# A change to a kernel

A Trainium2 kernel in raw Bass. Each change is traced through the code before it is run; then its result is given, and at the end why.

## The inputs

From the reference program:

~~~python
D_MODEL = 1024
BATCH = 1
SEQ = 1024
DEPTH = 2
DEC_BATCH = 8
DEC_SEQ = 8
PAST_LEN = 1024
PAGE_SIZE = 128
N_EVEN = (DEPTH + 1) // 2
N_ODD = DEPTH // 2
H_A = 8
HD_A = 64
W_A = H_A * HD_A
H_B = 8
BW_B = 64
W_B = H_B * BW_B
CONV_B = 4
C_LRU = 8.0
H_C = 8
CW_C = 128
W_C = H_C * CW_C
CHUNK = 128
D_FF = 3 * D_MODEL
CONV_F = 3
Q_BLOCK = 128
EPS = 1e-6
D_IN_EVEN = 3 * W_A + 2 * W_B
kernel_name = "stickbreak_rglru_chunkmlp_convffn_step"
~~~

The reference program's inputs, by name, type and shape:

~~~text
x_prompt: float32 [1, 1024, 1024]
x_sample: float32 [8, 8, 1024]
cache_k: float32 [1, 80, 128, 8, 64]
cache_v: float32 [1, 80, 128, 8, 64]
state_lru_h: float32 [1, 8, 512]
state_lru_conv: float32 [1, 8, 3, 512]
state_ffn_conv: float32 [2, 8, 2, 3072]
page_table: int32 [8, 8]
g_mix: float32 [2, 1024]
g_ffn: float32 [2, 1024]
w_in_even: float32 [1, 1024, 2560]
g_q: float32 [1, 64]
g_k: float32 [1, 64]
sb_bias: float32 [1, 8]
w_conv_lru: float32 [1, 4, 512]
b_conv_lru: float32 [1, 512]
w_rgate: float32 [1, 8, 64, 64]
b_rgate: float32 [1, 8, 64]
w_igate: float32 [1, 8, 64, 64]
b_igate: float32 [1, 8, 64]
lru_lambda: float32 [1, 8, 64]
w_out_even: float32 [1, 1024, 1024]
w_in_odd: float32 [1, 1024, 2048]
g_v: float32 [1, 1024]
w_spatial: float32 [1, 8, 128, 128]
b_spatial: float32 [1, 8, 128]
w_out_odd: float32 [1, 1024, 1024]
w_gate: float32 [2, 1024, 3072]
w_up: float32 [2, 1024, 3072]
w_ffn_conv: float32 [2, 3, 3072]
b_ffn_conv: float32 [2, 3072]
w_down: float32 [2, 3072, 1024]
~~~

## The kernel

This version passes the check below. Parts that the changes do not touch are left out, as marked.

~~~python
from contextlib import ExitStack
import concourse.bass as bass
from concourse import mybir
F32 = mybir.dt.float32
F32R = mybir.dt.float32r
BF16 = mybir.dt.bfloat16
ACT = mybir.ActivationFunctionType
ALU = mybir.AluOpType
P = 128
D = 1024
KT = D // P
SEQ = 1024
NSEQ, SLEN = 8, 8
NS = NSEQ * SLEN
CH = 364
T = 3 * CH
USED = SEQ + NS
PAGE, PAGES = 128, 8
# ... lines 19 to 59 left out
    def split_hi(self, act, n, half, par, free=None, dst=None):
# ... lines 61 to 88 left out
def dense(pe, bank, pairs, x_ready=None, freed=None):
    last = len(pairs) - 1
    mm = None
    for k, (w_hi, w_lo, x_hi, x_lo) in enumerate(pairs):
        for step, (w, x) in enumerate(((w_hi, x_hi), (w_lo, x_hi), (w_hi, x_lo))):
# ... lines 94 to 101 left out
class Core:
    def __init__(self, nc, ctx, dram):
# ... lines 104 to 109 left out
        self.ones = sb("all_ones", [P, P])
        self.par = sb("params", [P, 76])
        self.w = Weights(nc, ctx)
        self.ps = ctx.enter_context(nc.psum_tensor("psum_all", [P, 8, 512], F32))
# ... lines 114 to 140 left out
def square_slab(weight, col):
    return weight.rearrange("(k p) n -> p k n", p=P)[:, :, bass.ds(col, P)]
class Load:
# ... lines 144 to 147 left out
        self.core, self.row_tiles, self.prow, self.crow, self.hrow, self.sm = core, row_tiles, prow, crow, hrow, sm
# ... lines 149 to 194 left out
    def small_rows(self, pool):
# ... lines 196 to 210 left out
        pool.dma_start(self.core.bias[:, :], dr["sb_bias"].to_broadcast((P, 8))).then_inc(small_in, 16)
    def gpsimd(self, pool):
        core, w, const_ready, masks_ready = self.core, self.core.w, self.const_ready, self.masks_ready
        pool.sem_inc(w.s_lo, 2)
        pool.memset(core.ident[:, :], 0.0).then_inc(const_ready, 1)
        pool.memset(core.ones[:, :], 1.0).then_inc(const_ready, 1)
# ... lines 217 to 236 left out
        core = self.core
# ... lines 238 to 272 left out
        core = self.core
# ... lines 274 to 288 left out
    def scalar(self, act, norm, third_slab):
# ... lines 290 to 312 left out
        for i, t in enumerate((0, 1, 2, 3, 8)):
# ... lines 314 to 321 left out
    def vector(self, dve, norm):
        core, w = self.core, self.core.w
# ... lines 324 to 351 left out
        for i, t in enumerate((4, 5, 6, 7)):
# ... lines 353 to 355 left out
        core, sm, exp_ready = self.core, self.sm, self.exp_ready
# ... lines 357 to 387 left out
class Norm:
    PARTS = ((0, 384), (384, T))
    def __init__(self, core, tag, act_hi, act_lo, sums, roots, diagonals, junk, gain):
        self.core, self.hi, self.lo, self.sums, self.roots = core, act_hi, act_lo, sums, roots
# ... lines 392 to 420 left out
    def roots_act(self, act):
# ... lines 422 to 430 left out
        for c, (a, b) in enumerate(CUT_USED):
            act.wait_ge(self.s_mm, c + 1)
            act.copy(self.core.rb[:, a:b], self.core.ps[:, 6 + c % 2, 0:b - a]).then_inc(self.s_rb, 1)
    def rows_pe(self, pe):
        for c, (a, b) in enumerate(CUT_USED):
            pe.wait_ge(self.s_diagonal, 3 * c + 3)
            out = self.core.ps[:, 6 + c % 2, :]
            if c < 2:
                mm = pe.matmul(out[:, 0:b - a], self.core.ones[:, :], self.diagonals[:, a:b], start=True, stop=True)
            else:
                pe.wait_ge(self.s_rb, 1)
                pe.matmul(out[:, 0:SEQ - a], self.core.ones[:, :], self.diagonals[:, a:SEQ], start=True, stop=True)
                mm = pe.matmul(out[:, SEQ - a:b - a], self.core.ones[0:NS, :], self.diagonals[0:NS, SEQ:b],
# ... lines 444 to 451 left out
SIDE = (
# ... lines 453 to 466 left out
def side_items(step):
    for slot, items in enumerate(SIDE):
        if (step, slot) == (2, 11):
            items += (("input", -1),)
        for kind, which in items:
# ... lines 472 to 474 left out
            if kind == "gain" and (slot == 10) != (step == -1):
# ... lines 476 to 487 left out
            yield slot if step < 3 else 0, kind, which, group
# ... lines 489 to 494 left out
            n = (qb + 1) * P
            if n <= 512:
                units.append((pair, qb, 0, n, True, True, True))
            else:
                units.append((pair, qb, 512, n - 512, True, True, False))
                units.append((pair, qb, 0, 512, False, False, True))
    return units
def cached_items(slot):
    u, part = (slot - 1) // 3, (slot - 1) % 3
    if not 0 <= u < 4:
        return []
    keys = [[("K", 2 * u + a, 2 * c + h) for c in range(4) for h in range(2)] for a in range(2)]
    done = u > 0
    if part == 0:
        split = [("split", "q", 4)] if u == 3 else []
        return keys[0] + [("W", u - 1, h) for h in range(3) if done] + [("Z", 2 * u, 0)] + split
# ... lines 511 to 517 stand in the diff
    return range(len(SIDE) + (step == 3))
def slot_order(step, slot, units):
    per = len(units) // 4
    u = per * step + slot
    first = [("L", u, 0), ("L", u, 1)] if 0 <= u < len(units) else []
    turned = [("T", u - 1, 0), ("T", u - 1, 1)] if u > 0 else []
    opened = [("O", u - 1, 0)] if u > 0 and units[u - 1][5] else []
    items = [(kind, which, group) for s, kind, which, group in side_items(step) if s == slot]
# ... lines 526 to 531 stand in the diff
    def __init__(self, units):
        self.bank, self.before, self.at, self.emptied, self.edges = {}, {}, {}, {}, []
        last, count = {}, dict(lane=0, ring=0, tail=0, dve=0, act=0, filled=0, closed=0)
        edges = 0
        for u in units:
            edges += 2 * (not u[4])
            self.edges.append(edges)
        order = [(step, key) for step in range(-1, 4) for slot in slots_of(step)
                 for key in slot_order(step, slot, units)]
        order += [(3, ("W", 3, h)) for h in (2, 1, 0)]
        for step, key in order:
            kind, n, h = key
            if kind in ("x", "q", "k", "v", "g", "r", "i", "qs", "ks", "vt", "kt"):
                bank = count["lane"] if count["lane"] < 2 * LANES else count["lane"] % LANES
                count["lane"] += 1
            elif kind == "K" and n % 2 == 0 and h in (0, 1, 4, 5):
                bank = 3 + h % 2
            elif kind in ("L", "T", "K", "W", "P") and step == 3:
# ... lines 550 to 558 left out
            elif kind == "Z":
                if n % 2:
                    continue
                for half in range(2):
                    self.bank["Z", n // 2, half] = 3 + half
                    self.before["Z", n // 2, half] = last.get(3 + half)
                    last[3 + half] = ("Z", n // 2, half)
                    self.emptied["Z", n // 2, half] = (("kept_s", n + 2), ("taken_s", n + 2))
# ... lines 567 to 587 left out
def phase_even(core, mix, k_sample, spill):
    core.phase = "_even"
# ... lines 590 to 592 left out
    NU, PER = len(units), len(SIDE)
    KEYS, NEW = PAGES * PAGE, PAGES * PAGE + SLEN
    with ExitStack() as ctx:
# ... lines 596 to 603 left out
        xc, rt, it, at = (spare[:, k, :] for k in range(2, 6))
# ... lines 605 to 614 left out
        xs = sb("xb_sample", [P, NSEQ, 3 + SLEN])
        hf = sb("h0_term", [P, NSEQ])
# ... lines 617 to 621 left out
        wtr_s = spare[:, 0, 0:PAGES * P].rearrange("p (g r) -> p g r", g=PAGES)
        keep_s, take_s = xb[:, 0:NEW], flat(vtok[0][:, :, :])[:, 0:NEW]
        qd = nb[:, 0:4 * NSEQ * 32].rearrange("p (c s r) -> p c s r", c=4, s=NSEQ)
        table = sb("page_table", [1, NSEQ * PAGES], mybir.dt.int64)
        cst = sb("block_constants", [P, 16])
        row_bias = sb("row_bias", [P, 2])
        sel = sb("query_selector", [P, 4, SLEN])
        own = sb("own_blocks", [P, 2, 2])
        zn = sb("new_logits", [P, 4, SLEN])
        vn_odd = sb("v_new_odd", [SLEN, 512])
        softplus_steps = sb("softplus_steps", [P, 8, 4])
        with ExitStack() as proj:
            act_hi = proj.enter_context(nc.sbuf_tensor("in_hi_even", [P, KT, T], F32R))
            act_lo = proj.enter_context(nc.sbuf_tensor("in_lo_even", [P, KT, T], F32R))
        row_tiles = [mix[:, t, 0:D] for t in range(8)] + [flat(take_all)[0:NS, 0:D]]
        small_rows = flat(vtok[0])
        intake = Load(core, row_tiles, small_rows[0:74, 0:P], small_rows[0:24, P:P + 512],
                      small_rows[0:8, P + 512:P + 1024], softplus_steps)
        pages = sb("pages", [P, 4 * 4, T])
        def kp(q, g):
# ... lines 642 to 647 stand in the diff
        row_sums = kst.rearrange("p a t c -> p (a t c)")
        norm = Norm(core, "_even", act_hi, act_lo, row_sums[:, 0:9], row_sums[:, 16:25], flat(vtok[1]),
                    (nb, xb), lambda k: core.g_mix(0, k))
        filled, read_dve, read_act = sem("filled"), sem("read_by_dve"), sem("read_by_act")
        squared, scale_ready, normed, xc_ready, decay_ready, tanh_ready = (sem(n) for n in (
            "squared", "scale_ready", "normed", "xc_ready", "decay_ready", "tanh_ready"))
        m_ready, root_ready, gelu_ready, h_ready, mixed = (sem(n) for n in (
            "m_ready", "root_ready", "gelu_ready", "h_ready", "mixed"))
        bd_in, bd_zero, spilled, k_out0, k_out1, v_out, z_last = (sem(n) for n in (
            "bd_in", "bd_zero", "x_spilled", "k_out_even", "k_out_odd", "v_out", "last_logits_half"))
        kept, taken, scanned, edged, weighted, pv_done, o_out = (sem(n) for n in (
            "kept", "taken", "scanned", "edged", "weighted", "pv_done", "o_out"))
        bias_ready, dve_step, pk_tr, st_ready, stored = (sem(n) for n in (
            "bias_ready", "dve_step", "pk_tr", "st_ready", "stored"))
        tab_in, made, cst_in, bias_in, own_in, sel_ready, qd_ready = (sem(n) for n in (
            "table_in", "made", "cst_in", "bias_in", "own_in", "sel_ready", "qd_ready"))
        new_done, new_read, qk_done, kept_s, taken_s, after_done, w_ready, pv_s, om_ready, fin_done, o_stored = (
            sem(n) for n in ("new_qk_done", "new_read", "qk_done", "kept_s", "taken_s", "after_done", "w_ready",
                             "pv_s", "om_ready", "fin_done", "o_stored"))
        k_in = [sem(f"k_in{q}") for q in range(4)]
        v_in = [sem(f"v_in{a}") for a in range(2)]
        vn_in = [sem(f"vn_in{a}") for a in range(2)]
        k_out = (k_out0, k_out1)
        emptied_by = dict(dve=read_dve, act=read_act, kept=kept, taken=taken, o_out=o_out, st_ready=st_ready,
                          kept_s=kept_s, taken_s=taken_s)
# ... lines 673 to 675 left out
        def bank(key, a, b, rows=P):
# ... lines 677 to 680 left out
        def wait_filled(eng, key):
            eng.wait_ge(filled, banks.at[key])
        def wait_emptied(eng, key):
            for who, count in banks.emptied[key]:
                eng.wait_ge(emptied_by[who], count)
# ... lines 686 to 688 left out
        def _(sp):
# ... lines 690 to 702 left out
            def gates(j):
                if j:
                    wait_filled(sp, ("i", 2, j - 1))
                for g, name in enumerate(("w_rgate", "w_igate")):
# ... lines 707 to 716 left out
            def store_keys(j, chunks):
                cols = slice(j * P, (j + 1) * P)
                for c in chunks:
                    wait_emptied(sp, ("kt", c, j))
                    slot = (3 * j + c) % 2
                    if c < 2:
                        sp.dma_start(k_rows[:, 3 * c:3 * c + 3, cols], kst[:, slot, :, :]).then_inc(k_out[slot], 16)
                    else:
                        sp.dma_start(k_rows[:, 6:8, cols], kst[:, slot, 0:2, :]).then_inc(k_out[slot], 16)
                        sp.dma_start(k_new[:, cols], kst[0:NS, slot, 2, :]).then_inc(k_out[slot], 16)
# ... lines 727 to 731 left out
            k_cache, v_cache = (dr[name][0].rearrange("n t h d -> n t (h d)") for name in ("cache_k", "cache_v"))
            v_rows_new = dr["v_sample"][0].rearrange("s t h d -> s t (h d)")
            number = {}
            def read_number(s, pg):
                number[s, pg] = sp.value_load(table[:, bass.ds(s * PAGES + pg, 1)].bitcast(mybir.dt.int32)[0:1, 0:1],
                                              min_val=0, max_val=k_cache.shape[0] - 1)
            for j in range(4):
                for kind in "kvg" if j else "vg":
                    slab(kind, j)
                if j == 0:
                    sp.dma_start(table[:, :], dr["page_table"].rearrange("(o s) p -> o (s p)", o=1)).then_inc(tab_in, 16)
                    for r in range(16):
                        head = 2 * (r // 4) + r % 2
                        sp.dma_start(row_bias[8 * r:8 * r + 8, 0:1],
                                     dr["sb_bias"][:, head:head + 1].to_broadcast((8, 1))).then_inc(bias_in, 16)
# ... lines 747 to 755 left out
                if j == 2:
                    sp.wait_ge(tab_in, 16)
                    for s in range(4):
                        for pg in range(PAGES):
                            read_number(s, pg)
                elif j == 3:
                    for s in range(4, 6):
                        for pg in range(PAGES):
                            read_number(s, pg)
                store_keys(j, range(3 if j < 3 else 2))
                if j < 3:
                    store_values(j)
            def key_pages(u, half):
                for h in range(2):
                    q = 2 * half + h
                    s = 2 * u + half
                    if u:
                        wait_filled(sp, ("K", s - 2, 6 + h))
                    for g in range(4):
                        pg = 4 * h + g
# ... lines 776 to 793 stand in the diff
            store_keys(3, (2,))
            store_values(3)
            wait_emptied(sp, ("g", 2, 3))
            for u in range(4):
                if u < 3:
                    key_pages(u + 1, 0)
                value_pages(u)
                if u < 3:
                    key_pages(u + 1, 1)
                if u < 2:
                    for pg in range(PAGES):
                        read_number(6 + u, pg)
            sp.wait_ge(st_ready, 1)
            sp.dma_start(dr["lru_h_prompt"][0], st[0:1, :]).then_inc(stored, 16)
            sp.dma_start(dr["lru_h_sample"][0], st[1:9, :]).then_inc(stored, 16)
            sp.dma_start(dr["lru_conv_prompt"][0, 0], st[9:12, :]).then_inc(stored, 16)
            sp.dma_start(dr["lru_conv_sample"][0].rearrange("s j c -> (s j) c"), st[12:36, :]).then_inc(stored, 16)
# ... lines 811 to 819 left out
        def in_order(step, slot):
            return slot_order(step, slot, units)
        @block.tensor
        def _(pe):
# ... lines 824 to 826 left out
            def project(key, middle=None):
# ... lines 828 to 834 left out
                for k in range(KT):
# ... lines 836 to 838 left out
                    for s, (wt, xt) in enumerate(((w.hi, act_hi), (w.lo, act_hi), (w.hi, act_lo))):
# ... lines 840 to 855 left out
            def first_slab():
                for k in range(KT):
                    pe.wait_ge(norm.s_lo, KT + k + 1)
                    col = slice(k * P, (k + 1) * P)
                    for s, (wt, xt) in enumerate(((w.hi, act_hi), (w.lo, act_hi), (w.hi, act_lo))):
# ... lines 861 to 880 left out
            def rows(key):
# ... lines 882 to 887 left out
                for q, (t, m) in enumerate(tiles_of(c)):
# ... lines 889 to 891 left out
            def logits(u):
# ... lines 893 to 895 left out
                for h in range(2):
# ... lines 897 to 899 left out
                    mm = pe.matmul(bank(key, 0, n), mix[b:b + HD, pair, qb * P:(qb + 1) * P],
                                   kt[pair % 2][b:b + HD, lo:lo + n], start=True, stop=not diagonal,
                                   skip_group_check=True)
                    if not diagonal:
                        mm.then_inc(filled, 1)
                if diagonal:
                    for h in range(2):
                        pe.matmul(bank(("L", u, h), n - P, n), core.ident16[:, :], core.unseen[:, :], start=False,
                                  stop=True, skip_group_check=True).then_inc(filled, 1)
# ... lines 909 to 920 left out
            opened = {}
            def values(u):
                pair, qb, lo, n, _, opens, closes = units[u]
                if u % PER == 0:
                    wait_emptied(pe, ("vt", 2, pair))
                if opens:
                    opened[pair, qb] = ("O", u, 0)
                    free(("O", u, 0))
                o = banks.bank[opened[pair, qb]]
                wait_emptied(pe, ("T", u, 0))
                wait_emptied(pe, ("T", u, 1))
                for q in range(n // P):
                    for h in range(2):
                        b = h * HD
                        mm = pe.matmul(core.ps[b:b + HD, o, 0:P], vtok[pair % 2][:, lo // P + q, b:b + HD],
                                       wtr[:, h, q * P:(q + 1) * P], start=opens and q == 0,
                                       stop=closes and q == n // P - 1, skip_group_check=True)
                mm.then_inc(pv_done, 1)
# ... lines 939 to 944 left out
            def cached_keys(s, part):
                key = ("K", s, part)
# ... lines 947 to 949 left out
                if c == 0:
                    pe.wait_ge(k_in[q], 64 * (s // 2 + 1))
                for g in range(4):
                    mm = pe.transpose(bank(key, g * P, (g + 1) * P), kp(q, g)[:, c * P:(c + 1) * P], core.ident[:, :])
                mm.then_inc(filled, 1)
            def cached_logits(s):
                u, a = s // 2, s % 2
                wait_emptied(pe, ("K", s, 6))
                wait_emptied(pe, ("K", s, 7))
                pe.wait_ge(qd_ready, 5)
                for h in range(2) if s < NSEQ - 1 else (1, 0):
                    if a == 0:
                        free(("Z", u, h))
                    if s == NSEQ - 1 and h == 0:
                        mm.then_inc(z_last, 1)
                    for c in range(4):
                        mm = pe.matmul(core.ps[32 * c:32 * c + 32, 3 + h, :], qd[:, c, s, :],
                                       ktr[:, c, h * 512:(h + 1) * 512], start=a == 0, stop=a == 1,
                                       skip_group_check=True)
                mm.then_inc(qk_done, 1)
            def new_logits():
# ... lines 971 to 974 left out
                pe.matmul(new, core.ident[:, :], cst[:, 0:8].unsqueeze(1).to_broadcast((P, 4, 8)),
                          start=True, stop=False, skip_group_check=True)
                for s in range(NSEQ):
                    for c in range(4):
                        mm = pe.matmul(core.ps[32 * c:32 * c + 32, 7, (s // 2) * 8:(s // 2) * 8 + 8], qd[:, c, s, :],
                                       k_sample[:, c, SLEN * s:SLEN * (s + 1)], start=False, stop=s == NSEQ - 1,
                                       skip_group_check=True)
                mm.then_inc(new_done, 1)
            def cached_weights(u, part):
                key = ("W", u, part)
                free(key)
                pe.wait_ge(w_ready, u + 1 + (u == 3 and part == 0))
                if part == 2:
                    mm = pe.transpose(bank(key, 0, P, SLEN), take_s[:, KEYS:NEW], core.ident[:, :])
                else:
                    for g in range(4):
                        pg = 4 * part + g
                        mm = pe.transpose(bank(key, g * P, (g + 1) * P), take_s[:, pg * P:(pg + 1) * P],
                                          core.ident[:, :])
                mm.then_inc(filled, 1)
            def cached_values(u):
                if u:
                    pe.wait_ge(o_stored, u)
                else:
                    pe.wait_ge(new_read, 1)
                wait_emptied(pe, ("W", u, 2))
                for a in range(2):
                    pe.wait_ge(v_in[a], 128 * (u + 1))
                    pe.wait_ge(vn_in[a], 16 * (u + 1))
                    for pg in range(PAGES):
                        for c in range(4):
                            pe.matmul(core.ps[32 * c:32 * c + 32, 7, a * P:(a + 1) * P],
                                      wtr_s[:, pg, 32 * c:32 * c + 32], vp(a, pg)[:, c * P:(c + 1) * P],
                                      start=pg == 0, stop=False, skip_group_check=True)
                    for c in range(4):
# ... lines 1010 to 1033 stand in the diff
                for a in range(2):
                    mm = pe.matmul(core.ps[:, 7, 256 + a * 32:256 + a * 32 + 32], om[:, a, :],
                                   sel[:, :, :].rearrange("p c q -> p (c q)"), start=True, stop=True)
                mm.then_inc(fin_done, 1)
            intake.tensor(pe, first_chunk, first_rest)
            first_slab()
            for step in range(-1, 4):
                for slot in slots_of(step):
                    u = PER * step + slot
                    pending = u > 0 and step < 3
                    for key in in_order(step, slot):
                        kind, which, part = key
                        if kind == "L" and part == 0:
                            logits(which)
                        elif kind == "T" and part == 0 and step == 3:
                            weights(which)
# ... lines 1050 to 1057 left out
                            gate(key)
                        elif kind in ("qs", "ks"):
                            square_sums(key)
                        elif kind in ("vt", "kt"):
                            rows(key)
                        elif kind == "P":
                            states()
                        elif kind == "N":
                            new_logits()
                        elif kind == "K":
                            cached_keys(which, part)
                        elif kind == "Z":
                            cached_logits(which)
                        elif kind == "W":
                            cached_weights(which, part)
                        elif kind == "V":
# ... lines 1074 to 1084 stand in the diff
            intake.scalar(act, norm, lambda act: w.split_hi(act, 2, 1, 0, (filled, 3)))
            def sigmoids(u, by_head):
                pair, _, _, n, _, _, _ = units[u]
                if u == 0:
                    act.wait_ge(bias_ready, 1)
                if u >= 2:
                    wait_filled(act, ("T", u - 2, 1))
                    act.wait_ge(scanned, 2 * u)
                    if not units[u - 1][4]:
                        act.wait_ge(edged, banks.edges[u - 1])
                both = ((keep, -0.125, kept, nbias), (take, 0.125, taken, core.bias))
                for h, (dst, sign, done, bias) in ([(h, k) for h in range(2) for k in both] if by_head else
                                                   [(h, k) for k in both for h in range(2)]):
                    key = ("L", u, h)
                    if dst is keep:
                        wait_filled(act, key)
                    act.activation(dst[u % 2][h][:, 0:n], bank(key, 0, n), ACT.Sigmoid,
                                   scale=sign, bias=bias[:, 2 * pair + h:2 * pair + h + 1]).then_inc(done, 1)
            def transposed(u):
                n = units[u][3]
                wait_filled(act, ("T", u, 0))
                if u:
                    act.wait_ge(pv_done, u)
                act.copy(wtr[:, 0, 0:n], bank(("T", u, 0), 0, n)).then_inc(read_act, 1)
# ... lines 1109 to 1130 left out
            def cached_keys(s, part):
                wait_filled(act, ("K", s, part))
# ... lines 1133 to 1136 left out
                act.copy(ktr[:, part // 2, 0:512], bank(("K", s, part), 0, 512)).then_inc(read_act, 1)
            def cached_sigmoids(u):
                z = core.ps[:, 3:5, :]
                if u:
                    wait_filled(act, ("W", u - 1, 2))
# ... lines 1142 to 1146 left out
                act.activation(keep_s[:, KEYS:NEW], zn[:, u, :], ACT.Sigmoid, scale=-0.125, bias=row_bias[:, 1:2]
                               ).then_inc(kept_s, 1)
                act.activation(take_s[:, KEYS:NEW], zn[:, u, :], ACT.Sigmoid, scale=0.125, bias=row_bias[:, 0:1]
                               ).then_inc(taken_s, 1)
                if u == 3:
                    for h in (1, 0):
                        act.wait_ge(*((z_last, 1) if h else (qk_done, NSEQ)))
                        keys = slice(512 * h, 512 * h + 512)
                        act.activation(keep_s[:, keys], core.ps[:, 3 + h, :], ACT.Sigmoid, scale=-0.125,
                                       bias=row_bias[:, 1:2]).then_inc(kept_s, 1)
                        act.activation(take_s[:, keys], core.ps[:, 3 + h, :], ACT.Sigmoid, scale=0.125,
                                       bias=row_bias[:, 0:1]).then_inc(taken_s, 1)
                    return
                act.wait_ge(qk_done, 2 * u + 2)
                act.activation(keep_s[:, 0:KEYS].rearrange("p (h k) -> p h k", h=2), z, ACT.Sigmoid,
                               scale=-0.125, bias=row_bias[:, 1:2]).then_inc(kept_s, 1)
                act.activation(take_s[:, 0:KEYS].rearrange("p (h k) -> p h k", h=2), z, ACT.Sigmoid,
                               scale=0.125, bias=row_bias[:, 0:1]).then_inc(taken_s, 1)
            def cached_weights(u, part):
                key = ("W", u, part)
                wait_filled(act, key)
                if u:
                    act.wait_ge(pv_s, 2 * u)
                if part == 2:
                    act.copy(wtn, bank(key, 0, P, SLEN)).then_inc(read_act, 1)
                else:
                    act.copy(wtr_s[:, 4 * part:4 * part + 4, :].rearrange("p g r -> p (g r)"), bank(key, 0, 512)
                             ).then_inc(read_act, 1)
            def side(key):
# ... lines 1176 to 1225 left out
                elif kind == "K" and group % 2 == 0:
                    cached_keys(which, group)
                elif kind == "W":
                    cached_weights(which, group)
                elif kind == "sigmoid":
                    cached_sigmoids(which)
            for step in range(-1, 4):
                for slot in slots_of(step):
                    for key in in_order(step, slot):
# ... lines 1235 to 1242 left out
            for part in (2, 1, 0):
                cached_weights(3, part)
        @block.gpsimd
        def _(pool):
# ... lines 1247 to 1272 left out
            for step in range(-1, 4):
                for slot in slots_of(step):
                    for kind, which, part in in_order(step, slot):
# ... lines 1276 to 1281 left out
        def _(dve):
# ... lines 1283 to 1289 left out
            def scan(u, h):
                _, _, _, n, diagonal, _, _ = units[u]
                row = keep[u % 2][h][:, 0:n][:, ::-1]
# ... lines 1293 to 1295 left out
                dve.tensor_tensor_scan(row, row, core.ones[:, 0:1].to_broadcast((P, n)),
                                       1.0 if diagonal else keep[(u - 1) % 2][h][:, 0:1], ALU.mult, ALU.mult
                                       ).then_inc(scanned, 1)
            def transposed(u):
                n = units[u][3]
                wait_filled(dve, ("T", u, 1))
                if u:
                    dve.wait_ge(pv_done, u)
                dve.tensor_copy(wtr[:, 1, 0:n], bank(("T", u, 1), 0, n)).then_inc(read_dve, 1)
            opened = {}
            def output(u):
                pair, qb, _, _, _, opens, closes = units[u]
                if opens:
                    opened[pair, qb] = ("O", u, 0)
                if closes:
                    dve.wait_ge(pv_done, u + 1)
                    dve.tensor_copy(mix[:, pair, qb * P:(qb + 1) * P], bank(opened[pair, qb], 0, P)
                                    ).then_inc(o_out, 1)
# ... lines 1314 to 1342 left out
            def conv_sample(i):
# ... lines 1344 to 1352 left out
                for j in (2, 1, 0):
                    o.after()
                    step = dve.scalar_tensor_tensor(xcs, xs[:, :, j:j + SLEN], tap(j), xcs, ALU.mult, ALU.add)
# ... lines 1356 to 1405 left out
                    for a in range(2):
                        col = 16 * a + 8 * h
                        dve.tensor_copy(qd[b:b + HD, :, a::2, col:col + 8], src[:, :, a::2, :]).then_inc(qd_ready, 1)
            def cached_keys(s, part):
                wait_filled(dve, ("K", s, part))
                if s:
                    dve.wait_ge(qk_done, s)
                else:
                    dve.wait_ge(mixed, 4)
                dve.tensor_copy(ktr[:, part // 2, 512:1024], bank(("K", s, part), 0, 512)).then_inc(read_dve, 1)
            def cached_after(u):
                dve.wait_ge(kept_s, 2 * u + 2)
                row = keep_s[:, ::-1]
                dve.tensor_tensor_scan(row, row, core.ones[:, 0:1].to_broadcast((P, NEW)), 1.0, ALU.mult, ALU.mult
                                       ).then_inc(after_done, 1)
                dve.wait_ge(after_done, u + 1)
# ... lines 1422 to 1441 stand in the diff
                    dve.wait_ge(fin_done, u)
                dve.tensor_tensor(om.rearrange("p a (h d) -> p (a h) d", h=2),
                                  core.ps[:, 7, 0:2 * P].rearrange("p (b d) -> p b d", b=4),
                                  own[:, :, :].rearrange("p a h -> p (a h)").unsqueeze(2).to_broadcast((P, 4, HD)),
                                  ALU.mult).then_inc(om_ready, 1)
            def cached_store(u):
                dve.wait_ge(fin_done, u + 1)
                for a in range(2):
                    s = 2 * u + a
                    ins = dve.tensor_copy(mix[:, 0:4, SEQ + SLEN * s:SEQ + SLEN * (s + 1)],
                                          core.ps[:, 7, 256 + 32 * a:288 + 32 * a].rearrange("p (c q) -> p c q", q=SLEN))
                ins.then_inc(o_stored, 1)
            def side(key):
                kind, which, group = key
                if kind in SLABS:
                    evacuate(key)
# ... lines 1458 to 1464 left out
                                             ).then_inc(normed, 1)
                    if r:
                        dve.wait_ge(normed, 2 * group + 2)
                        o.did(dve.tensor_copy(k_sample[:, group, :], kt[group % 2][:, SEQ:SEQ + NS]))
                elif kind == "gain":
                    gain(group)
                elif kind == "input":
                    input_term(group)
                elif kind == "scan":
                    recur(group)
                elif kind == "out":
                    dve.wait_ge(gelu_ready, group + 1)
                    dve.wait_ge(h_ready, group + 1)
                    tile = mix[:, 4 + group, :]
                    dve.tensor_tensor(tile, xc, tile, ALU.mult).then_inc(mixed, 1)
                elif kind == "K" and group % 2:
# ... lines 1481 to 1494 stand in the diff
                    if (step, slot) == (2, 11):
                        queries()
                    order = in_order(step, slot)
                    apart = step == 3 and [key[0] for key in order[0:4]] in (["L", "L", "K", "K"], ["L", "L", "T", "T"])
                    for key in order:
                        if key[0] == "L":
# ... lines 1501 to 1509 stand in the diff
            output(NU - 1)
            cached_masked(3)
            cached_store(3)
    core.slabs += 4 * GROUP
    w.skew += 4 * GROUP
class Squares:
    def __init__(self, core, tag, sq, banks):
        self.core, self.sq, self.sum_banks = core, sq, banks
        def sem(name):
            return core.sem(name + tag)
        self.s_sq, self.s_sum, self.s_mm, self.s_root, self.s_rb = (
            sem(n) for n in ("squares", "sq_sums", "sum_mm", "roots", "rb_ready"))
    def square(self, act, m):
        if m >= 2:
            act.wait_ge(self.s_sum, m - 1)
        act.activation(halves(self.core.rb[:, 0:USED]) if m == 0 else self.square_at(m),
# ... lines 1526 to 1538 left out
    def sums_pe(self, pe, which):
        for c in which:
# ... lines 1541 to 1543 left out
            pe.matmul(self.core.ps[:, self.sum_banks + c % 2, 0:width(c)], self.core.ones[:, :], self.core.rb[:, chunk(c)],
                      start=True, stop=True).then_inc(self.s_mm, 1)
    def roots_act(self, act, which=(0, 1, 2)):
# ... lines 1547 to 1579 left out
        self.core, self.layer, self.par, self.state, self.rows_free = core, layer, par, state, rows_free
# ... lines 1581 to 1595 left out
        ps, ident = self.core.ps, self.core.ident
# ... lines 1597 to 1601 left out
        ps = self.core.ps
# ... lines 1603 to 1608 left out
        self.core, self.src, self.hi, self.lo = core, src, operand[:, :, 0, :], operand[:, :, 1, :]
# ... lines 1610 to 1686 left out
class Ffn(Squares):
# ... lines 1688 to 1691 left out
    GROUPS = (("d", True), ("a", True), ("bb", True), ("a", False), ("bb", False), ("d", True), ("a", False))
# ... lines 1693 to 1695 left out
        self.core, self.layer, self.mem, self.buf, self.params = core, layer, mem, buf, params
# ... lines 1697 to 1734 left out
    def sums_pe(self, pe, which):
# ... lines 1736 to 1738 left out
        for c in which:
            out = self.core.ps[:, self.sum_bank(c), 0:width(c)]
            pe.matmul(out, self.core.ones[:, :], self.core.rb[:, chunk(c)], start=True, stop=False,
                      skip_group_check=True)
            a, b = c * CH, c * CH + width(c)
            for h in range(2):
                lo, hi = max(a, HALF * h), min(b, HALF * (h + 1))
                if lo < hi:
                    mm = pe.matmul(out[:, lo - a:hi - a], self.core.ones[:, :], late[:, h, lo - HALF * h:hi - HALF * h],
                                   start=False, stop=True, skip_group_check=True)
# ... lines 1749 to 1965 left out
    def multiply(self, pe, n, i, x_low=None):
        name, first = self.GROUPS[i]
# ... lines 1968 to 1972 left out
        mm = None
        for at, (q, s) in enumerate(order):
# ... lines 1975 to 1977 left out
            for h in range(2):
                mm = pe.matmul(self.core.ps[:, b + h, 0:HB], wt[:, q * P:(q + 1) * P], xt[:, q, HB * h:HB * (h + 1)],
                               start=first and at == 0, stop=at == len(order) - 1, skip_group_check=True)
# ... lines 1981 to 2009 left out
    def tensor(self, pe, before=None, behind=None):
# ... lines 2011 to 2194 left out
    def tile_dve(self, dve, m):
        for which, (i, h) in enumerate(((B21, 0), (B22, 1)) if m % 2 else ((B11, 0),)):
# ... lines 2197 to 2262 left out
    def add_out(self, dve, n, i):
        dve.wait_ge(self.product, self.done(n, i))
        dve.wait_ge(self.act_out, 4 * n + {1: 1 if n else 2, 4: 3, 6: 4}[i])
        if i == 6:
            dst = self.target(n, 1).rearrange("p (c h n) -> p c h n", c=2, h=2)
            src = self.group("a").unsqueeze(1).to_broadcast((P, 2, 2, HB))
# ... lines 2269 to 2308 left out
    def add_residual(self, dve, n, i):
# ... lines 2310 to 2319 left out
        if i == 6:
            dst = low[:, 0:USED].rearrange("p (c h n) -> p c h n", c=2, h=2)
            src = self.group("a").unsqueeze(1).to_broadcast((P, 2, 2, HB))
# ... lines 2323 to 2475 left out
class Rows:
    def __init__(self, core, ffn, ys, ysample):
        self.core, self.ffn, self.ys, self.ysample = core, ffn, ys, ysample
        self.turned, self.act_copied, self.dve_copied, self.s_turned, self.s_copied, self.s_stored = (
            core.sem(n + "_rows") for n in ("turned", "act_copied", "dve_copied", "s_turned", "s_copied", "s_stored"))
        self.stored = [core.sem(f"stored{k}_rows") for k in range(3)]
    def tensor(self, pe, m):
# ... lines 2483 to 2492 left out
        for t in range(8) if m < KT - 1 else (5, 6, 7, 0, 1, 2, 3, 4):
# ... lines 2494 to 2498 left out
            if t == 3 or t == (7 if m < KT - 1 else 4):
                mm.then_inc(self.turned, 1)
# ... lines 2501 to 2514 left out
    def scalar(self, act, m):
# ... lines 2516 to 2518 left out
        act.wait_ge(self.turned, 2 * m + 1)
# ... lines 2520 to 2524 left out
    def vector(self, dve, m):
# ... lines 2526 to 2528 left out
        dve.wait_ge(self.turned, 2 * m + 2)
# ... lines 2530 to 2550 left out
class Odd:
    def __init__(self, core, operand, buf, ffn, lead):
        self.core, self.hi, self.lo = core, operand[:, :, 0, :], operand[:, :, 1, :]
# ... lines 2554 to 2571 left out
    def sync(self, sp, next_slabs):
# ... lines 2573 to 2580 left out
        for s in range(NSEQ):
# ... lines 2582 to 2584 left out
        sp.dma_start(b.bs[:, :, :].rearrange("p h t -> p (h t)"), dr["b_spatial"].rearrange("o h t -> o (h t)")
                     .to_broadcast((P, 8 * P))).then_inc(self.rows_in, 16)
        sp.dma_start(b.gv[:, :, :].rearrange("p h t -> p (h t)"), dr["g_v"].to_broadcast((P, 8 * P))
# ... lines 2588 to 2624 left out
    def project(self, pe, h, is_u):
        w, n0 = self.core.w, self.n0
        w.wait_ready(pe, n0 + 2 * h + is_u)
        for c in range(3):
# ... lines 2629 to 2633 left out
            for k in range(KT):
                col = slice(k * P, (k + 1) * P)
                for s, (wm, xm) in enumerate(((w.hi, self.hi), (w.lo, self.hi), (w.hi, self.lo))):
# ... lines 2637 to 2640 left out
    def first(self, pe):
# ... lines 2642 to 2644 left out
        for k in range(KT):
# ... lines 2646 to 2649 left out
            for s, (wm, xm) in enumerate(((w.hi, self.hi), (w.lo, self.hi), (w.hi, self.lo))):
# ... lines 2651 to 2691 left out
    def tensor(self, pe):
        self.first(pe)
# ... lines 2694 to 2704 left out
    def last(self, pe):
# ... lines 2706 to 2709 left out
        for k in range(KT):
# ... lines 2711 to 2713 left out
            for s, (wm, xm) in enumerate(((w.hi, self.hi), (w.lo, self.hi), (w.hi, self.lo))):
# ... lines 2715 to 2721 left out
    def scalar(self, act, out):
        w, n0, b, ps = self.core.w, self.n0, self.buf, self.core.ps
# ... lines 2724 to 2731 left out
        def squares(h):
# ... lines 2733 to 2736 left out
            for i, (t, n) in enumerate(((0, 4), (4, 4), (8, 1))):
# ... lines 2738 to 2780 left out
    def vector(self, dve, out):
        b, ps, rb = self.buf, self.core.ps, self.core.rb
# ... lines 2783 to 2806 left out
        def combine(h):
            for i in range(3):
                if i < 2:
# ... lines 2810 to 2812 left out
                    bias = b.bs[:, h, :].unsqueeze(1).to_broadcast((P, 4, P))
                    dve.wait_ge(self.mix_done, 2 * h + i + 1)
                else:
# ... lines 2816 to 2818 left out
                    bias = b.bs[:, h, 0:SLEN].unsqueeze(1).to_broadcast((P, NSEQ, SLEN))
# ... lines 2820 to 2854 left out
def phase_rest(core, mix, spill, hidden):
    core.phase = ""
# ... lines 2857 to 2871 left out
    mem.xs = at("gate_sample", [P, 2, NSEQ, 2 + SLEN], misc + 1920)
# ... lines 2873 to 3031 left out
        core = Core(nc, ctx, dram)
# ... lines 3033 to 3041 left out
OUTS = [("y_prompt", (1, SEQ, D)), ("y_sample", (NSEQ, SLEN, D)),
        ("k_prompt", (1, 1, SEQ, 8, HD)), ("v_prompt", (1, 1, SEQ, 8, HD)),
        ("k_sample", (1, NSEQ, SLEN, 8, HD)), ("v_sample", (1, NSEQ, SLEN, 8, HD)),
        ("lru_h_prompt", (1, 1, 512)), ("lru_h_sample", (1, NSEQ, 512)),
        ("lru_conv_prompt", (1, 1, 3, 512)), ("lru_conv_sample", (1, NSEQ, 3, 512)),
        ("chunk_v_prompt", (1, 1, P, D)), ("chunk_v_sample", (1, NSEQ, SLEN, D)),
        ("ffn_conv_prompt", (2, 1, 2, FF)), ("ffn_conv_sample", (2, NSEQ, 2, FF))]
# ... lines 3049 to 3052 left out
def kernel(**inputs):
# ... lines 3054 to 3061 left out
        if a.dtype.kind in "iu":
# ... lines 3063 to 3065 left out
    for i, (name, shape) in enumerate(OUTS):
# ... lines 3067 to 3070 left out
~~~

## The check

Each version is built for the chip and then run in the instruction-level simulator with its race detector on. The run must end, and the outputs must be finite and agree with the reference within bounds. A version can fail by a data race, a semaphore race, a deadlock, NaN or inf, wrong values, a read of memory that it has not written, or a refusal by the build. The simulator fills memory that was never written with NaN and refuses most reads of bytes that still belong to an earlier tile. The race detector takes semaphore waits and drains, with what follows from them, as order. Queue order serves between TensorE's matmuls and transposes, except in the row-tile case below; on another engine it does not order a compute instruction's write after an earlier compute instruction's read, whatever the distance. It also counts as data races, when nothing orders them, two engines on one PSUM bank and 32-partition quadrant, reads included; two matmuls from different row tiles of one tiling mode into one bank and quadrant; and two Pool instructions in which different Q7 cores both read or both write the same 16 partitions, the cores being counted from each operand's start partition. A wait on an engine's compute instruction covers its earlier compute instructions. Most reads of SBUF or PSUM bytes last written under another tensor's name are refused, padding included.

## Change 1, to the kernel above

~~~diff
--- before.py
+++ after.py
@@ -511,7 +511,7 @@
     if part == 1:
         return ([("V", u - 1, 0)] if done else [("N", 0, 0)]) + keys[1]
     if u == 3:
-        return [("F", 2, 0), ("Z", 7, 0), ("sigmoid", 3, 0)]
+        return [("Z", 7, 0), ("F", 2, 0), ("sigmoid", 3, 0)]
     last = [("P", 0, 0)] if u == 1 else []
     return [("Z", 2 * u + 1, 0)] + ([("F", u - 1, 0)] if done else []) + [("sigmoid", u, 0)] + last
 def slots_of(step):
@@ -526,6 +526,8 @@
     if step < 3 or slot == 0:
         return first + turned + items + opened
     items = cached_items(slot)
+    if ("Z", 7, 0) in items:
+        return first + items + turned + opened
     early = 4 if any(key[0] == "K" for key in items) else 0
     return first + items[0:early] + turned + items[early:] + opened
 class BankTable:
@@ -642,6 +644,8 @@
             return pages[:, 4 * q + g, 0:512]
         def vp(a, pg):
             return pages[:, PAGES * a + pg, 512:1024]
+        def last_vp(a, pg):
+            return vp(1, pg) if a else kp(pg // 4, pg % 4)
         om = vt[:, 0:2 * P].rearrange("p (a c) -> p a c", a=2)
         wtn = vt[0:SLEN, 2 * P:3 * P]
         vn = [core.rb[0:SLEN, 0:512], vn_odd[:, :]]
@@ -776,18 +780,27 @@
                         sp.dma_start(kp(q, g), k_cache[bass.ds(number[s, pg], 1)].rearrange("o t c -> (o t) c")
                                      ).then_inc(k_in[q], 16)
             def value_pages(u):
+                def page(a, pg, place, landed):
+                    sp.dma_start(place, v_cache[bass.ds(number.pop((2 * u + a, pg)), 1)].rearrange("o t c -> (o t) c")
+                                 ).then_inc(landed, 16)
+                def new_rows(a):
+                    sp.dma_start(vn[a], v_rows_new[2 * u + a]).then_inc(vn_in[a], 16)
+                if u == NSEQ // 2 - 1:
+                    for pg in range(PAGES):
+                        if pg % 4 == 0:
+                            wait_filled(sp, ("K", 2 * u, 6 + pg // 4))
+                        page(0, pg, last_vp(0, pg), k_in[pg // 4])
                 for a in range(2):
-                    s = 2 * u + a
                     if u:
-                        sp.wait_ge(pv_s, s - 1)
-                    for pg in range(PAGES):
-                        sp.dma_start(vp(a, pg),
-                                     v_cache[bass.ds(number.pop((s, pg)), 1)].rearrange("o t c -> (o t) c")
-                                     ).then_inc(v_in[a], 16)
+                        sp.wait_ge(pv_s, 2 * u + a - 1)
+                        new_rows(a)
+                    if a or u < NSEQ // 2 - 1:
+                        for pg in range(PAGES):
+                            page(a, pg, vp(a, pg), v_in[a])
                 if u == 0:
                     sp.wait_ge(v_out, 128)
-                for a in range(2):
-                    sp.dma_start(vn[a], v_rows_new[2 * u + a]).then_inc(vn_in[a], 16)
+                    new_rows(0)
+                    new_rows(1)
             wait_filled(sp, ("g", 1, 3))
             key_pages(0, 0)
             key_pages(0, 1)
@@ -1010,24 +1023,26 @@
                         mm = pe.matmul(core.ps[32 * c:32 * c + 32, 7, a * P:(a + 1) * P], wtn[:, 32 * c:32 * c + 32],
                                        vn[a][:, c * P:(c + 1) * P], start=False, stop=True, skip_group_check=True)
                     mm.then_inc(pv_s, 1)
-            def last_values():
+            def last_values(part, a):
                 pe.wait_ge(o_stored, 3)
-                for part in (1, 0):
-                    wait_emptied(pe, ("W", 3, part))
-                    for a in range(2):
-                        if part:
-                            pe.wait_ge(v_in[a], 128 * 4)
-                            pe.wait_ge(vn_in[a], 16 * 4)
-                            for c in range(4):
-                                pe.matmul(core.ps[32 * c:32 * c + 32, 7, a * P:(a + 1) * P], wtn[:, 32 * c:32 * c + 32],
-                                          vn[a][:, c * P:(c + 1) * P], start=a == 0, stop=False, skip_group_check=True)
-                        for pg in range(4 * part, 4 * part + 4):
-                            for c in range(4):
-                                mm = pe.matmul(core.ps[32 * c:32 * c + 32, 7, a * P:(a + 1) * P],
-                                               wtr_s[:, pg, 32 * c:32 * c + 32], vp(a, pg)[:, c * P:(c + 1) * P],
-                                               start=False, stop=part == 0 and pg == 3, skip_group_check=True)
-                        if part == 0:
-                            mm.then_inc(pv_s, 1)
+                wait_emptied(pe, ("W", 3, part))
+                if part:
+                    wait_emptied(pe, ("W", 3, 2))
+                    pe.wait_ge(vn_in[a], 16 * 4)
+                    for c in range(4):
+                        pe.matmul(core.ps[32 * c:32 * c + 32, 7, a * P:(a + 1) * P], wtn[:, 32 * c:32 * c + 32],
+                                  vn[a][:, c * P:(c + 1) * P], start=a == 0, stop=False, skip_group_check=True)
+                if a:
+                    pe.wait_ge(v_in[1], 128 * 4)
+                else:
+                    pe.wait_ge(k_in[part], 64 * 5)
+                for pg in range(4 * part, 4 * part + 4):
+                    for c in range(4):
+                        mm = pe.matmul(core.ps[32 * c:32 * c + 32, 7, a * P:(a + 1) * P],
+                                       wtr_s[:, pg, 32 * c:32 * c + 32], last_vp(a, pg)[:, c * P:(c + 1) * P],
+                                       start=False, stop=part == 0 and pg == 3, skip_group_check=True)
+                if part == 0:
+                    mm.then_inc(pv_s, 1)
             def cached_finish(u):
                 pe.wait_ge(om_ready, u + 1)
                 pe.wait_ge(sel_ready, 6)
@@ -1074,11 +1089,16 @@
                             cached_values(which)
                         elif kind == "F":
                             cached_finish(which)
-                    if u > 0:
+                    if 0 < u < NU:
                         values(u - 1)
-            for part in (2, 1, 0):
-                cached_weights(3, part)
-            last_values()
+            cached_weights(3, 2)
+            cached_weights(3, 1)
+            values(NU - 1)
+            last_values(1, 0)
+            cached_weights(3, 0)
+            last_values(1, 1)
+            last_values(0, 0)
+            last_values(0, 1)
             cached_finish(3)
         @block.scalar
         def _(act):
@@ -1422,20 +1442,24 @@
                 dve.wait_ge(taken_s, 2 * u + 2)
                 dve.tensor_tensor(take_s[:, 0:NEW - 1], take_s[:, 0:NEW - 1], keep_s[:, 1:NEW], ALU.mult
                                   ).then_inc(w_ready, 1)
-            def last_after():
-                edge = ((512, NEW, NEW - 1), (0, 512, 512))
-                for half, (a, b, end) in enumerate(edge):
-                    dve.wait_ge(kept_s, 8 + half)
-                    row = keep_s[:, a:b][:, ::-1]
-                    if half:
-                        dve.wait_ge(after_done, 4)
-                    dve.tensor_tensor_scan(row, row, core.ones[:, 0:1].to_broadcast((P, b - a)),
-                                           keep_s[:, b:b + 1] if half else 1.0, ALU.mult, ALU.mult
-                                           ).then_inc(after_done, 1)
-                    dve.wait_ge(after_done, 4 + half)
-                    dve.wait_ge(taken_s, 8 + half)
-                    dve.tensor_tensor(take_s[:, a:end], take_s[:, a:end], keep_s[:, a + 1:end + 1], ALU.mult
-                                      ).then_inc(w_ready, 1)
+            def last_after(half):
+                a, b, end = ((512, NEW, NEW - 1), (0, 512, 512))[half]
+                dve.wait_ge(kept_s, 8 + half)
+                row = keep_s[:, a:b][:, ::-1]
+                if half:
+                    dve.wait_ge(after_done, 4)
+                dve.tensor_tensor_scan(row, row, core.ones[:, 0:1].to_broadcast((P, b - a)),
+                                       keep_s[:, b:b + 1] if half else 1.0, ALU.mult, ALU.mult
+                                       ).then_inc(after_done, 1)
+                dve.wait_ge(after_done, 4 + half)
+                dve.wait_ge(taken_s, 8 + half)
+                dve.tensor_tensor(take_s[:, a:end], take_s[:, a:end], keep_s[:, a + 1:end + 1], ALU.mult
+                                  ).then_inc(w_ready, 1)
+            def last_weights():
+                last_after(0)
+                transposed(NU - 1)
+                cached_store(2)
+                last_after(1)
             def cached_masked(u):
                 dve.wait_ge(pv_s, 2 * u + 2)
                 if u:
@@ -1481,14 +1505,14 @@
                     cached_keys(which, group)
                 elif kind == "V":
                     cached_masked(which)
-                elif kind == "F":
+                elif kind == "F" and which < 2:
                     cached_store(which)
                 elif kind == "sigmoid":
-                    last_after() if which == 3 else cached_after(which)
+                    last_weights() if which == 3 else cached_after(which)
             for step in range(-1, 4):
                 for slot in slots_of(step):
                     u = PER * step + slot
-                    if u > 1:
+                    if u > 1 and (step, slot) != (3, 1):
                         output(u - 2)
                     if (step, slot) == (2, 0):
                         selectors()
@@ -1501,9 +1525,11 @@
                             if key[2] == 0 or not apart:
                                 scan(key[1], key[2])
                         elif key[0] == "T":
-                            if key[2] == 1:
+                            if key[2] == 1 and key[1] < NU - 1:
                                 transposed(key[1])
                         else:
+                            if (step, key[0]) == (3, "out"):
+                                output(u - 1)
                             side(key)
                         if apart and key == order[3]:
                             scan(order[1][1], 1)
~~~

### Trace

1. The hunks, in order.
- `cached_items`, u=3 part 2: `Z,7` now precedes `F,2`.
- `slot_order`: the slot holding `Z,7` puts `turned` after `items`.
- `last_vp`: sequence 6's value pages go to `kp(pg // 4, pg % 4)`, columns 0:512 of `pages`.
- `value_pages`: u=3, a=0 pages count on `k_in[0..1]`; `vn[a]` loads move up behind `pv_s`.
- `last_values(part, a)`: split in four; bank 7, `k_in`, `v_in[1]`, `vn_in`, `pv_s`, `o_stored`.
- PE tail: `values(NU - 1)` and `W,3,0` are interleaved with it.
- DVE: `last_after(half)`, `last_weights` (`wtr`, `read_dve`, `o_stored`, `w_ready`).
- DVE loop: `F,2` and `T,47,1` handled in `last_weights`; one `output` moves from slot (3,1) to before `"out"`.

2. Numbers. Per pair, qb 0..3 give one unit and qb 4..7 two: 12, so NU=48 with four pairs. `per = len(units) // 4` is 12, and `u % PER == 0` marks a new pair, so PER=12. Step 3 has slots 0..12, u=36+slot. Slot 12: u=48, `first` is empty, `units[47][5]` is False. Old order: T47,0, T47,1, F2, Z7, sigmoid 3. New: Z7, F2, sigmoid 3, T47,0, T47,1.

3. Do the `BankTable` counts shift? `Z` with `n % 2` hits `continue`. `cached_logits` increments `qk_done` and `z_last`, `cached_finish` increments `fin_done`, the sigmoids `kept_s`/`taken_s`; none touches `filled`, `read_act` or `read_dve`. PE still fills T47,0, T47,1, W3,2, W3,1, W3,0 in that order. ACT still reads T47,0, then W 2,1,0. DVE's last printed `read_dve` is still T47,1, issued once, since the loop skips it with `key[1] < NU - 1`. The ring's bank numbers (lines 550 to 558, 567 to 587) are left out, but the ring keys keep their relative order.

4. Can the new loads overwrite key pages still being read? `key_pages` has `q = 2 * half + h`, `s = 2 * u + half`, so sequence 6 sits in q=0,1. Its keys run as part `2 * c + h`; parts 6 and 7 are the last for h=0 and h=1. pg 0..3 land in `kp(0, 0..3)` after `wait_filled(sp, ("K", 6, 6))`; pg 4..7 land in `kp(1, 0..3)` after `("K", 6, 7)`. That increment is attached to the last transpose of the key, and a wait on it covers earlier PE instructions. The write follows every read.

5. Is `k_in` counted rightly? `key_pages` adds 4×16=64 per trip: 64, 128, 192, 256 for u=0..3. Four more pages give 320 = `64 * 5`. PE's wait for 256 (s=6, `c == 0`) comes before the K6,6 and K6,7 transposes that release the new DMAs, so no new increment can meet it. `last_values(1,0)` reads pg 4..7 = `kp(1, ·)` behind `k_in[1]`; `(0,0)` reads `kp(0, ·)` behind `k_in[0]`. Both waits are final totals, the only value that means all data landed per the Trainium skill's DMA page.

6. `v_in`: index 0 stops at 384, last awaited by `cached_values(2)`; index 1 reaches 512, awaited for a=1. `vp(1, pg)` at u=3 is loaded after `pv_s >= 6`, the end of V2's a=1 matmuls. `number.pop((6, pg))` and `(7, pg)` come after `key_pages(3, 0)` and `(3, 1)`, issued on trip u=2; each entry is popped once.

7. Does the earlier `new_rows(a)` hit a live `vn[a]`? `cached_values(u-1)` increments `pv_s` on its last `vn[a]` matmul, giving 2(u-1)+a+1 = 2u+a-1, exactly the wait: u=1 needs 1 and 2, u=3 needs 5 and 6. PE's wait on the previous `vn_in` total precedes that increment, so the semaphore steps are ordered too. The DRAM source is covered by `sp.wait_ge(v_out, 128)` on trip 0, earlier on SP.

8. SP deadlock? `value_pages(3)` first needs K6 (slot 10), fed by `key_pages(3, 0)`; then `pv_s` 5 and 6 from V2 (slot 11), fed by `value_pages(2)`. Both are issued on trip u=2.

9. Tail, by hand. PE Z7 needs K7,6 and K7,7 emptied, both slot 11. F2 needs `om_ready` 3 from `cached_masked(2)`, slot 11. ACT sigmoids need `z_last` and `qk_done` 8: `kept_s` reaches 8 on h=1, 9 on h=0. DVE `last_after(0)` gives `w_ready` 4. PE fills T47 after F2. DVE `transposed(47)` needs that and `pv_done` 47 from `values(46)` in slot 11. `cached_store(2)` needs `fin_done` 3 and gives `o_stored` 3. PE W3,2 and W3,1 need `w_ready` 4; `values(47)` needs both T47 copies; `last_values(1,0)` needs `o_stored` 3; W3,0 needs `w_ready` 5 from `last_after(1)`, which waits only on ACT's sigmoids and DVE's own `after_done`. Any `free` of a W bank points at a key earlier in table order, whose reader does not wait on W. The chain has no cycle.

10. Bank 7. DVE's `cached_store(2)` read is separated from PE's writes by `fin_done` 3 before and `o_stored` 3 after. Call (1,0) opens with `start=a == 0` true on each quadrant, clearing the bits of the bank; columns 0:128 accumulate. Call (1,1) opens with start false onto columns 128:256, bits clear, so it overwrites and then adds: the one-`first_mm` idiom of the Trainium skill's PSUM page, whose condition of disjoint columns holds. W3,0 falls in between; were its bank 7 it would clear the bits, but its bank comes from the left-out lines, and `cached_values` addresses 7 directly, so it is likely another one. `pv_s` becomes 7 on (0,0), 8 on (0,1); `cached_masked(3)` waits 8.

11. SBUF in the tail. ACT's W3,0 copy writes `wtr_s[:, 0:4]` while calls (1,·) read pages 4..7: disjoint; calls (0,·) have `wait_emptied(pe, ("W", 3, part))`. `wtn` is covered by the added wait on W3,2. `last_after(1)` writes `take_s[:, 0:512]` while W3,1 and W3,2 read 512 onward. Its seed `keep_s[:, 512:513]` is behind `after_done` 4. `transposed(47)` rewrites `wtr[:, 1]` only after `pv_done` 47.

12. The moved `output`. Step 3 side items all go to slot 0, u=36, so `output(35)` runs there and slot 1 skips it; `opened` for pair 2, qb 7 was set by `output(34)` at the head of slot 0. It waits `pv_done` 36, from `values(35)` at the end of PE's slot 0, which needs T35,0 and T35,1; `turned` precedes `items` on ACT and DVE. It writes `mix[:, 2, 896:1024]`, last read by `logits(35)`, earlier on PE than `values(35)`. `o_out` keeps its order. `SIDE` and the filter of `side_items` are left out, so a second `"out"` in step 3, or a PE item of slot 0 depending on DVE work after `"out"`, cannot be tested.

13. Weighing. The printed lines show no unordered access, no miscount and no cycle; no space is added and the new operands are slices of `pages` of the shape `vp` had. The riskiest new access is the DMA of value pages over `kp(0..1, g)`, closed by `wait_filled(sp, ("K", 2 * u, 6 + pg // 4))` on the write side and `pe.wait_ge(k_in[part], 64 * 5)` on the read side. The residual doubt lies in step 12 and the unseen bank numbers. The forecast is a pass.

Verdict before the run: it passes the check (chance of passing: 82 in 100).

### Result

The version passed the check. It also gave the right result on a Trainium2 chip.

## Why change 1 passed

A near version failed with a semaphore race:

~~~text
SemaphoreRace: PE (I-5057) waits for semaphore $191 v_in0_even >= 384, which can be met by SP (I-1116) (incremented it to 272), SP (I-1117) (incremented it to 288), SP (I-1118) (incremented it to 304), SP (I-1119) (incremented it to 320), SP (I-1120) (incremented it to 336), SP (I-1121) (incremented it to 352), SP (I-1122) (incremented it to 368), SP (I-1123) (incremented it to 384) and also by SP (I-1177) (incremented it to 400), SP (I-1178) (incremented it to 416), SP (I-1179) (incremented it to 432), SP (I-1180) (incremented it to 448), SP (I-1182) (incremented it to 464), SP (I-1183) (incremented it to 480), SP (I-1184) (incremented it to 496), SP (I-1185) (incremented it to 512): on har [cut]
~~~

From that version to this one:

~~~diff
--- before.py
+++ after.py
@@ -781,7 +781,7 @@
                                      ).then_inc(k_in[q], 16)
             def value_pages(u):
-                def page(a, pg, place):
+                def page(a, pg, place, landed):
                     sp.dma_start(place, v_cache[bass.ds(number.pop((2 * u + a, pg)), 1)].rearrange("o t c -> (o t) c")
-                                 ).then_inc(v_in[a], 16)
+                                 ).then_inc(landed, 16)
                 def new_rows(a):
                     sp.dma_start(vn[a], v_rows_new[2 * u + a]).then_inc(vn_in[a], 16)
@@ -790,5 +790,5 @@
                         if pg % 4 == 0:
                             wait_filled(sp, ("K", 2 * u, 6 + pg // 4))
-                        page(0, pg, last_vp(0, pg))
+                        page(0, pg, last_vp(0, pg), k_in[pg // 4])
                 for a in range(2):
                     if u:
@@ -797,5 +797,5 @@
                     if a or u < NSEQ // 2 - 1:
                         for pg in range(PAGES):
-                            page(a, pg, vp(a, pg))
+                            page(a, pg, vp(a, pg), v_in[a])
                 if u == 0:
                     sp.wait_ge(v_out, 128)
@@ -1029,9 +1029,12 @@
                 if part:
                     wait_emptied(pe, ("W", 3, 2))
-                    pe.wait_ge(v_in[a], 128 * 4)
                     pe.wait_ge(vn_in[a], 16 * 4)
                     for c in range(4):
                         pe.matmul(core.ps[32 * c:32 * c + 32, 7, a * P:(a + 1) * P], wtn[:, 32 * c:32 * c + 32],
                                   vn[a][:, c * P:(c + 1) * P], start=a == 0, stop=False, skip_group_check=True)
+                if a:
+                    pe.wait_ge(v_in[1], 128 * 4)
+                else:
+                    pe.wait_ge(k_in[part], 64 * 5)
                 for pg in range(4 * part, 4 * part + 4):
                     for c in range(4):
~~~

The weak spot is the early load of sequence 6's value pages. `value_pages(3)` issues them behind `wait_filled(sp, ("K", 2 * u, 6 + pg // 4))` alone, with K6 in slot 10, while `cached_values(2)` in slot 11 waits `pe.wait_ge(v_in[a], 128 * (u + 1))`, 384 for a=0.

The near version counted them with `.then_inc(v_in[a], 16)`. The message shows PE I-5057's wait for 384 on `v_in0_even` met by eight increments from 272 to 384 (trip u=2) and also by eight from 400 to 512 (trip u=3, the early pages, the only ones that raise `v_in[0]` past 384). Before the change, `sp.wait_ge(pv_s, s - 1)`, 5 for s=6, held those loads until that wait had passed.

The Trainium skill's page "DMA: Bandwidth & Descriptors" gives the rule and agrees with the message: two DMAs in flight on one semaphore can fill the count before the first has landed. Harm on a chip was not run.

`page(0, pg, last_vp(0, pg), k_in[pg // 4])` keeps it right. `v_in[0]` ends at 3×128=384. PE's wait for 256 on `k_in[q]` comes before the K6,6 and K6,7 transposes that release the new DMAs, and `pe.wait_ge(k_in[part], 64 * 5)` waits for the final total, 256+4×16=320.

The trace in hindsight. Steps 5 and 6 decided it: `v_in[0]` stops at 384, and the new increments on `k_in` are released only after PE's wait for 256, then awaited at 320. Steps 3 and 10 rested on the left-out bank lines, step 4 on the left-out mapping of part to `q` and `c` in `cached_keys`, step 9 on the unseen `free`, and step 12 on `SIDE`. The pass settles these doubts for this build: the W3,0 fill did not spoil bank 7's sums, and the moved `output` caused neither a cycle nor a miscount.

To carry over. When a DMA is issued earlier than the wait that used to gate it, check every pending wait on the semaphore it increments: each wait, or the increments it counts, must be ordered before the new issue, or the wait must be for the total with every increment in flight, the new DMA's included. Ordering the destination bytes does not order the count.
